# A change to a kernel

A Trainium2 kernel in raw Bass. Each change is traced through the code before it is run; then its result is given, and at the end why.

## The inputs

From the reference program:

~~~python
D_MODEL = 1024
BATCH = 1
SEQ = 256
DEPTH = 1
DEC_BATCH = 8
DEC_SEQ = 8
PAST_LEN = 2048
PAGE_SIZE = 128
MIX_WIDTH = D_MODEL
ATTN_WIDTH = MIX_WIDTH // 2
CONV_CH = MIX_WIDTH - ATTN_WIDTH
N_HEADS = 8
HEAD_DIM = ATTN_WIDTH // N_HEADS
MOBA_BLOCK = 256
MOBA_TOPK = 3
Q_CHUNK = 32
CONV_K = 31
GN_GROUPS = 8
D_FF = ((8 * D_MODEL // 3 + 255) // 256) * 256
DEEPNORM_ALPHA = (2.0 * DEPTH) ** 0.25
DEEPNORM_BETA = (8.0 * DEPTH) ** -0.25
LN_EPS = 1e-5
NEG_INF = -1e30
kernel_name = 'hymba_moba_conformer_macaron_decoder_step'
_drawn_inputs = setup_inputs
def setup_inputs(seed: int = 0) -> dict:
    key = jax.random.key(seed)
    ks = jax.random.split(key, 32)
    n_pages = PAST_LEN // PAGE_SIZE
    n_pool = (DEC_BATCH * n_pages * 5) // 4
    f32 = jnp.float32
    def nrm(k, shape, s):
        return jax.random.normal(k, shape, f32) * s
    w_in = nrm(ks[8], (DEPTH, D_MODEL, 3 * ATTN_WIDTH + 2 * CONV_CH), D_MODEL ** -0.5)
    w_in = w_in.at[:, :, 2 * ATTN_WIDTH:3 * ATTN_WIDTH].multiply(DEEPNORM_BETA)
    page_table = jax.random.permutation(ks[5], n_pool)[:DEC_BATCH * n_pages].reshape(DEC_BATCH, n_pages).astype(jnp.int32)
    return {
        'x_prompt': nrm(ks[0], (BATCH, SEQ, D_MODEL), 1.0),
        'x_sample': nrm(ks[1], (DEC_BATCH, DEC_SEQ, D_MODEL), 1.0),
        'cache_k': nrm(ks[2], (DEPTH, n_pool, N_HEADS, PAGE_SIZE, HEAD_DIM), 1.0),
        'cache_v': nrm(ks[3], (DEPTH, n_pool, N_HEADS, PAGE_SIZE, HEAD_DIM), 1.0),
        'state_conv': nrm(ks[4], (DEPTH, DEC_BATCH, CONV_K - 1, CONV_CH), 1.0),
        'page_table': page_table,
        'c_prompt': nrm(ks[6], (BATCH, D_MODEL), 1.0),
        'c_sample': nrm(ks[7], (DEC_BATCH, D_MODEL), 1.0),
        'w_ada': nrm(ks[9], (DEPTH, D_MODEL, 9 * D_MODEL), D_MODEL ** -0.5),
        'b_ada': nrm(ks[10], (DEPTH, 9 * D_MODEL), 0.02),
        'ffn1_wg': nrm(ks[11], (DEPTH, D_MODEL, D_FF), D_MODEL ** -0.5),
        'ffn1_wu': nrm(ks[12], (DEPTH, D_MODEL, D_FF), D_MODEL ** -0.5),
        'ffn1_wd': nrm(ks[13], (DEPTH, D_FF, D_MODEL), D_FF ** -0.5 * DEEPNORM_BETA),
        'w_in': w_in,
        'w_dw': nrm(ks[14], (DEPTH, CONV_K, CONV_CH), CONV_K ** -0.5),
        'b_dw': nrm(ks[15], (DEPTH, CONV_CH), 0.02),
        'gn_g': 1.0 + nrm(ks[16], (DEPTH, CONV_CH), 0.05),
        'gn_b': nrm(ks[17], (DEPTH, CONV_CH), 0.02),
        'beta_attn': 1.0 + nrm(ks[18], (DEPTH, ATTN_WIDTH), 0.05),
        'beta_conv': 1.0 + nrm(ks[19], (DEPTH, CONV_CH), 0.05),
        'w_out': nrm(ks[20], (DEPTH, MIX_WIDTH, D_MODEL), MIX_WIDTH ** -0.5 * DEEPNORM_BETA),
        'ffn2_wg': nrm(ks[21], (DEPTH, D_MODEL, D_FF), D_MODEL ** -0.5),
        'ffn2_wu': nrm(ks[22], (DEPTH, D_MODEL, D_FF), D_MODEL ** -0.5),
        'ffn2_wd': nrm(ks[23], (DEPTH, D_FF, D_MODEL), D_FF ** -0.5 * DEEPNORM_BETA),
        'ln_g': 1.0 + nrm(ks[24], (DEPTH, 3, D_MODEL), 0.05),
        'ln_b': nrm(ks[25], (DEPTH, 3, D_MODEL), 0.02),
    }
def setup_inputs(seed=0):
    import zlib
    import numpy as np
    out = dict(_drawn_inputs(seed))
    spreads = {}
    factors = {'b_dw': 8.0, 'gn_g': 7.606, 'gn_b': 22.089, 'beta_attn': 64.0, 'beta_conv': 8.0}
    for name, (base, spread) in spreads.items():
        noise = np.random.default_rng([zlib.crc32(name.encode()), seed]).standard_normal(out[name].shape)
        drawn = base * np.exp(spread * noise) if base else spread * noise
        out[name] = __import__('jax').numpy.asarray(drawn.astype(out[name].dtype))
    for name, factor in factors.items():
        out[name] = (out[name] * factor).astype(out[name].dtype)
    return out
~~~

## The kernel

This version passes the check below. Parts that the changes do not touch are left out, as marked.

~~~python
from contextlib import ExitStack
import numpy as np
import concourse.bass as bass
from concourse import mybir
F32 = mybir.dt.float32
F32R = mybir.dt.float32r
I32 = mybir.dt.int32
U32 = mybir.dt.uint32
ALU = mybir.AluOpType
ACT = mybir.ActivationFunctionType
AX = mybir.AxisListType.X
AXY = mybir.AxisListType.XY
P = 128
D = 1024
NCH = D // P
# ... lines 16 to 18 left out
T = SEQ + NS
# ... lines 20 to 33 left out
EPS = 1e-5
# ... lines 35 to 37 left out
UMAX = NCH * UC
# ... lines 39 to 41 left out
C_ID, C_SEL, C_LN, C_GN, C_REL = 0, P, P + 16, 2 * P + 16, 3 * P + 16
# ... lines 43 to 46 left out
C_M = C_RC + 8
C_EPS = C_M + 1
C_SUM = C_EPS + 1
C_SWAP = C_SUM + P
# ... lines 51 to 57 stand in the diff
    c[:, C_ID:C_ID + P] = np.eye(P)
    c[:, C_LN:C_LN + P] = 1.0 / D
    c[:, C_GN:C_GN + P] = (p[:, None] // 64 == p[None, :] // 64) / 64.0
    for at, q0, keys in ((0, 0, P), (P, P, 2 * P)):
# ... lines 62 to 70 left out
    key = np.arange(120) - 56
    ok = (key[None, :] >= 0) & (key[None, :] <= t[:, None]) & (r[:, None] == h[:, None] % 2)
    c[:, C_OWN:C_OWN + 120] = np.where(ok, m[:, None] * (key[None, :] - t[:, None]), NEG)
    c[:, C_IOTA:C_IOTA + 8] = np.arange(8)[None, :]
# ... lines 75 to 80 stand in the diff
        for r_ in range(2):
            at = C_TURN + QG * (2 * e + r_)
            c[:, at:at + QG] = ((h[:, None] == 2 * (col[None, :QG] // 8) + e) & (r[:, None] == r_) & (t[:, None] == col[None, :QG] % 8))
    c[:, C_GSUM:C_GSUM + 2] = (p[:, None] // 64 == np.arange(2)[None, :]) / 64.0
    c[:, C_GOUT:C_GOUT + P] = p[:, None] % QG == col[None, :] // 64
# ... lines 86 to 142 left out
def slot_before(phase, u):
    if phase[0] == WIN[0]:
        if u == 0:
            return -1
        return phase[0] + u - (2 if u == WIN[2] - 1 else 3)
    if phase[0] == WOUT[0]:
        return (WIN[0] + 9, WIN[0] + 8, WIN[0] + 6, WOUT[0])[u]
# ... lines 150 to 156 stand in the diff
        def sb(name, shape, dt=F32, stack=es):
            return stack.enter_context(nc.sbuf_tensor(name, shape, dt))
        def sem(name):
            return es.enter_context(nc.semaphore(name))
        bank = es.enter_context(nc.psum_tensor("bank", [P, 8, 512], F32))
        con = sb("con", [P, C_N])
        xT = sb("xT", [P, NCH, T])
        yT = sb("yT", [P, NCH, T])
        mh = sb("mh", [P, NCH, T], F32R)
        with ExitStack() as scope:
            s_even = sb("s_even", [P, NCH * T], F32, scope)
        ml = sb("ml", [P, NCH, T], F32R)
# ... lines 169 to 181 left out
        fold_g = sb("fold_g", [P, 2, NCH, 9])
        fold_b = sb("fold_b", [P, 2, NCH, 9])
        cT = sb("cT", [P, NCH, QG])
        pages = sb("pages", [1, DB * NPG], I32)
        tmp = sb("tmp", [P, 4, T])
# ... lines 187 to 194 left out
        with ExitStack() as scope:
            yrow = sb("yrow", [P, 3, D], F32, scope)
# ... lines 197 to 230 left out
        csam = tmp[:, :, :].rearrange("p a t -> p (a t)")[0:NS, 2 * T:2 * T + CC]
# ... lines 232 to 241 left out
        def kT_view(k, half):
            return kT[:, k % 2, 1024 * half:1024 * half + 1024].rearrange("p (x n q) -> p x q n", x=4, q=2)
        def bank_keys(half):
            return bank[:, 2 * half:2 * half + 2, :].rearrange("p b (x q n) -> p (b x) q n", x=2, q=2)
        ident = con[:, C_ID:C_ID + P]
        lnones = con[:, C_LN:C_LN + P]
        gnones = con[:, C_GN:C_GN + P]
        ld_c, c_t, ld_ident = sem("ld_c"), sem("c_t"), sem("ld_ident")
        ld_con, ld_par, ld_x, ld_pages, ld_state = sem("ld_con"), sem("ld_par"), sem("ld_x"), sem("ld_pages"), sem("ld_state")
        raw_in = [sem(f"raw_in{k}") for k in range(RING)]
        kv_in = [sem(f"kv_in{k}") for k in range(KV_RING)]
        w_hi, w_lo, w_used, ada_used = sem("w_hi"), sem("w_lo"), sem("w_used"), sem("ada_used")
        ada_in = [sem("ada_in0"), sem("ada_in1")]
        wo_in = [sem("wo_in0"), sem("wo_in1")]
        par_t, x_t, c_zero, c_silu, par_ready, x_in = (sem(n) for n in ("par_t", "x_t", "c_zero", "c_silu", "par_ready", "x_in"))
        ada_row, ada_t, ada_out = (sem(n) for n in ("ada_row", "ada_t", "ada_out"))
        m_ready, mh_ready, ml_ready, ax_ready, y_ready = (sem(n) for n in ("m_ready", "mh_ready", "ml_ready", "ax_ready", "y_ready"))
# ... lines 259 to 265 stand in the diff
        h_ready = [sem("h_ready1"), sem("h_ready2")]
        hh_ready = [sem("hh_ready1"), sem("hh_ready2")]
        hl_ready = [sem("hl_ready1"), sem("hl_ready2")]
        n_ready = sem("n_ready")
        dve_step, act_step, pool_step = sem("dve_step"), sem("act_step"), sem("pool_step")
        win_mm, sig_ready, glu_ready, u_out = (sem(n) for n in ("win_mm", "sig_ready", "glu_ready", "u_out"))
        tok_t, tok_out, st_t, st_in, gl_t, gl_out = (sem(n) for n in ("tok_t", "tok_out", "st_t", "st_in", "gl_t", "gl_out"))
        pad_ready, conv_ready = sem("pad_ready"), sem("conv_ready")
        ps_mm, ps_ready, pmax_ready, pexp, pp_ready, pp_t, pp_out, pv_mm, pv_out = (
            sem(n) for n in ("ps_mm", "ps_ready", "pmax_ready", "pexp", "pp_ready", "pp_t", "pp_out", "pv_mm", "pv_out"))
        q_zero, q_ready = sem("q_zero"), sem("q_ready")
        gs_copy, gsum_ready, gate_mm, nmax_ready, swap_mm, rsum_mm, ri_ready = (
            sem(n) for n in ("gs_copy", "gsum_ready", "gate_mm", "nmax_ready", "swap_mm", "rsum_mm", "ri_ready"))
        kt_ready, kt_low, kt_high, k_used, s_evac, own_ready, eb_ready, ex_ready, pt_ready, pt_evac, v_used, av_evac = (
            sem(n) for n in ("kt_ready", "kt_low", "kt_high", "k_used", "s_evac", "own_ready", "eb_ready", "ex_ready",
                             "pt_ready", "pt_evac", "v_used", "av_evac"))
        acc_ready, acc_evac, at_mm = sem("acc_ready"), sem("acc_evac"), sem("at_mm")
        conv_prompt, conv_sample = sem("conv_prompt"), sem("conv_sample")
        gm_mm, gc_ready, gq_ready, gv_mm, gs_ready, gx_ready, gy_ready = (
            sem(n) for n in ("gm_mm", "gc_ready", "gq_ready", "gv_mm", "gs_ready", "gx_ready", "gy_ready"))
        gr_ready, ge_mm = sem("gr_ready"), sem("ge_mm")
        ysum_step = sem("ysum_step")
        fold_step, fold_ready = sem("fold_step"), sem("fold_ready")
        out_t, out_row, stored = sem("out_t"), sem("out_row"), sem("stored")
        stored_early, stored_conv = sem("stored_early"), sem("stored_conv")
# ... lines 291 to 305 left out
        def page_numbers(b, engine=mybir.EngineType.SP):
            _, page = nc.values_load_multi_w_load_instructions(
# ... lines 308 to 310 left out
        def load_pages(eng, cache, kvi, page, xs=range(4)):
            slot = kv_raw(kvi)
            for x in xs:
                src = i["cache_" + cache][0][bass.ds(page[2 * x], 1)]
                if cache == "k":
                    eng.dma_start(slot[:, 512 * x:512 * x + 512], src.rearrange("a h (g r) d -> (a h g) (r d)", r=8)).then_inc(kv_in[kv_slot(kvi)], 16)
                else:
                    eng.dma_start(slot[x:P:4, :].rearrange("p (h f) -> p h f", h=NH),
                                  src.rearrange("a h (g r) d -> g (a h) (r d)", r=4)).then_inc(kv_in[kv_slot(kvi)], 16)
        @block.sync
        def _(sp):
            sp.dma_start(con[:, 0:C_LN], i["consts"][:, 0:C_LN]).then_inc(ld_ident, 16)
            def slot_of(phase, u):
                return (phase[1] + u) % RING
            def load(phase, u, src, size, wait):
# ... lines 326 to 328 left out
                sp.dma_start(raw[:, k, 0:size].rearrange("p (k c) -> p k c", c=UC), src).then_inc(raw_in[k], 16)
# ... lines 330 to 365 left out
            sp.dma_start(con[:, C_LN:C_N], i["consts"][:, C_LN:C_N]).then_inc(ld_con, 16)
# ... lines 367 to 414 left out
            for u in range(2, WOUT[2]):
                load(WOUT, u, cols(i["w_out"], slice(UC * u, UC * u + UC)), NCH * UC, (v_used, 24 + u - 1))
# ... lines 417 to 419 left out
            for n in range(6):
                half, tt = n // 3, n % 3
                w = P if tt < 2 else NS
                c = slice(512 * half, 512 * half + 512)
                sp.wait_ge(out_row, n + 1)
                dst = o["y_prompt"][0, P * tt:P * tt + P, c] if tt < 2 else o["y_sample"].rearrange("b t f -> (b t) f")[:, c]
                sp.dma_start(dst, yrow[0:w, tt, c]).then_inc(stored, 16)
# ... lines 427 to 430 left out
        def _(pool):
            def y_sums(n):
                for q in range(1, 4):
# ... lines 434 to 436 left out
                    pool.tensor_tensor(tmp[:, 3, :], yT[:, 0, :] if q == 1 else tmp[:, 3, :], yT[:, q, :], ALU.add).then_inc(ysum_step, 1)
            def late_sum(n, q):
# ... lines 439 to 443 left out
                pool.tensor_tensor(tmp[:, 3, :], yT[:, 4, :] if q == 5 else tmp[:, 3, :], yT[:, q, :], ALU.add).then_inc(ysum_step, 1)
            def square_sum(n, q):
                pool.wait_ge(sq_ready, 8 * n + q + 1)
                if q > 1:
                    pool.wait_ge(sqsum_step, 6 * n + q - 1)
                pool.tensor_tensor(tmp[:, 2, :], tmp[:, 0, :] if q == 1 else tmp[:, 2, :], tmp[:, q % 2, :], ALU.add).then_inc(sqsum_step, 1)
            def norm(n):
                y_sums(n)
                for q in range(1, 5):
                    square_sum(n, q)
                late_sum(n, 5)
# ... lines 455 to 464 stand in the diff
            pool.dma_start(prow[0:72, 0, :], i["b_ada"].rearrange("o (r f) -> (o r) f", f=P)).then_inc(ld_par, 16)
            pool.dma_start(prow[72:96, 0, :], i["ln_g"].rearrange("o j (r f) -> (o j r) f", f=P)).then_inc(ld_par, 16)
            pool.dma_start(prow[96:120, 0, :], i["ln_b"].rearrange("o j (r f) -> (o j r) f", f=P)).then_inc(ld_par, 16)
            for n, name in enumerate(("b_dw", "gn_g", "gn_b", "beta_attn", "beta_conv")):
# ... lines 469 to 474 left out
            for n in range(2):
                pool.tensor_tensor(fold_g[:, n], sc[:, n], par1[:, 72 + 8 * n:80 + 8 * n].unsqueeze(2).to_broadcast([P, 8, 9]), ALU.mult)
                ins = pool.tensor_tensor(fold_b[:, n], sc[:, n], par1[:, 96 + 8 * n:104 + 8 * n].unsqueeze(2).to_broadcast([P, 8, 9]), ALU.mult)
# ... lines 478 to 482 left out
            pool.tensor_scalar(par1[:, 72:88], par1[:, 72:88], ALPHA, None, ALU.mult)
            pool.tensor_scalar(par1[:, 96:112], par1[:, 96:112], ALPHA, None, ALU.mult).then_inc(fold_ready, 1)
# ... lines 485 to 492 left out
            for c in range(1, NCC):
                pool.wait_ge(glu_ready, c + 1)
                acc_c = yT[:, NCC + c, :]
                sam = cbuf[:, c, ST + SEQ:CB].rearrange("p (b k) -> p b k", b=DB)
                for k in range(TAPS):
                    w = dwT[:, NCC * k + c:NCC * k + c + 1]
                    to = acc_c if k == 0 else tmp[:, k % 2, :]
                    more = (par2[:, c:c + 1], ALU.mult, ALU.add) if k == 0 else (None, ALU.mult)
# ... lines 501 to 512 left out
        def _(act):
            def hi(phase, u, size=NCH * UC, more=0):
# ... lines 515 to 528 left out
                act.copy(wh(slot_w(phase, u))[:, 0:size], landed(phase, u)[:, 0:size]).then_inc(w_hi, 1)
# ... lines 530 to 536 left out
            def ada_rows(a, a_, b=4):
# ... lines 538 to 540 left out
                act.copy(rows[:, a_ % 2, :], bank[:, b + a_ % 2, 0:UC]).then_inc(ada_row, 1)
            def split_m(u):
                for n in mod_chunks(u):
                    act.wait_ge(m_ready, n + 1)
                    act.copy(mh[:, n, :], yT[:, n, :]).then_inc(mh_ready, 1)
            for u in range(ADA0):
                ada_rows(u, u)
                if u == X_AT:
                    for n in range(6):
                        act.wait_ge(x_t, n + 1)
                        tt, half = n // 2, n % 2
                        w = P if tt < 2 else NS
                        act.copy(xT[:, 4 * half:4 * half + 4, P * tt:P * tt + w],
# ... lines 554 to 558 left out
            def up(ffn, phase, down):
                gr, sr, hr, hhr = g_ready[ffn], silu_ready[ffn], h_ready[ffn], hh_ready[ffn]
                def body(pair, pair_):
# ... lines 562 to 567 left out
                    for cc in range(2):
# ... lines 569 to 574 left out
                        act.activation(tmp[:, cc, :], bank[:, cc, 0:T], ACT.Silu).then_inc(sr, 1)
# ... lines 576 to 579 left out
                    for cc in range(2):
                        act.wait_ge(hr, 2 * pair + cc + 1)
                        act.copy(hh[:, bass.ds(2 * pair + cc, 1), :].rearrange("p a t -> p (a t)"), tmp[:, 2 + cc, :]).then_inc(hhr, 1)
# ... lines 583 to 585 left out
            def square(n, q):
# ... lines 587 to 592 left out
                act.activation(tmp[:, q % 2, :], yT[:, q, :], ACT.Square).then_inc(sq_ready, 1)
# ... lines 594 to 605 left out
                        square(n, 4)
                        square(n, 5)
            def norm(n, first, meanwhile=lambda: None):
                act.wait_ge(ld_con, 16)
# ... lines 610 to 622 stand in the diff
                        act.wait_ge(m_ready, 8 * (1 + n) + q + 1)
                        act.copy(mh[:, q, :], uT[:, q, :]).then_inc(mh_ready, 1)
                    elif q % 2:
                        continue
                    act.wait_ge(xn_ready, 8 * n + q + 1)
                    act.activation(xT[:, q, :], yT[:, q, :], ACT.Identity, scale=par1[:, 72 + 8 * n + q:73 + 8 * n + q],
                                   bias=par1[:, 96 + 8 * n + q:97 + 8 * n + q]).then_inc(x_ready, 1)
# ... lines 630 to 632 left out
            def tokens_out(e):
# ... lines 634 to 636 left out
                act.copy(tok[:, :, f:f + 256], bank[:, 4, :].rearrange("p (g c) -> p g c", g=2)).then_inc(tok_out, 1)
                act.wait_ge(tok_t, 2 * e + 2)
                act.copy(sam[:, f:f + 256], bank[0:NS, 5, 0:256]).then_inc(tok_out, 1)
            def queries_spread():
                act.wait_ge(u_out, 12)
                act.wait_ge(q_zero, 2)
                for e in range(2):
                    act.copy(qo[64 * e:64 * e + 64, :, :, 24 * e:24 * e + DT].rearrange("p b m t -> p m b t"),
                             uT[64 * e:64 * e + 64, 0:NHP, SEQ:T].rearrange("p m (b t) -> p m b t", b=DB))
                for r in range(2):
                    for e in range(2):
                        at = 16 * e + 8 * r
                        ins = act.copy(qb[64 * r:64 * r + 64, :, :, :].rearrange("p b (m e) c -> p m e b c", e=2)[:, :, e, :, at:at + DT],
                                       uT[64 * e:64 * e + 64, 0:NHP, SEQ:T].rearrange("p m (b t) -> p m b t", b=DB))
                ins.then_inc(q_ready, 1)
            def glu_rows():
                act.wait_ge(gl_t, 1)
                act.copy(cout, bank[0:ST, 6, :]).then_inc(gl_out, 1)
                act.wait_ge(gl_t, 2)
                act.copy(csam, bank[0:NS, 7, :]).then_inc(gl_out, 1)
            def prompt_exp(h):
                act.wait_ge(pmax_ready, h + 1)
                for q, (a, b) in enumerate(((0, P), (P, 3 * P))):
                    ins = act.activation(ps_[:, h % 3, a:b], ps_[:, h % 3, a:b], ACT.Exp, bias=pm[:, h % 3, q:q + 1],
                                         accum_out=pz[:, h % 3, q:q + 1])
                ins.then_inc(pexp, 1)
            def prompt_turned(h):
# ... lines 664 to 666 left out
                act.copy(ppT[:, h % 2, :], bank[:, 7, 0:384]).then_inc(pp_out, 1)
            def prompt_out(m):
                act.wait_ge(pv_mm, 2 * m + 2)
                act.copy(yT[:, m, 0:SEQ], bank[:, 5, 256:512]).then_inc(pv_out, 1)
            for u, b in enumerate(WIN_ORDER):
                for cc in range(2):
# ... lines 673 to 675 left out
                    src = bank[:, 2 * (u % 2) + cc, 0:T]
                    if c >= 16:
                        act.activation(yT[:, c - 16, :], src, ACT.Sigmoid).then_inc(sig_ready, 1)
                    elif c < 4:
                        act.mul(uT[:, c, :], src, HD ** -0.5).then_inc(u_out, 1)
                    elif c < 12:
                        act.copy(uT[:, c, :], src).then_inc(u_out, 1)
# ... lines 683 to 715 left out
            def keys_low(j, between={}):
# ... lines 717 to 721 left out
                for k in range(8):
# ... lines 723 to 728 left out
                    act.copy(kT_view(k, 0), bank_keys(0)).then_inc(kt_low, 1)
# ... lines 730 to 747 left out
            def probs_turned(j):
                for r in range(4):
                    act.wait_ge(pt_ready, 5 * j + r + 1)
                    act.copy(pT[:, 512 * r:512 * r + 512], bank[:, 4 + r % 2, :]).then_inc(pt_evac, 1)
                act.wait_ge(pt_ready, 5 * j + 5)
                act.copy(po[:, :], bank[0:NS, 6, 0:2 * P]).then_inc(pt_evac, 1)
# ... lines 754 to 757 left out
            def group_squares():
                act.wait_ge(stored_conv, 16 * DB)
                for c in range(NCC):
                    act.wait_ge(gc_ready, c + 1)
                    act.activation(tmp[:, c, :], yT[:, NCC + c, :], ACT.Square).then_inc(gq_ready, 1)
# ... lines 763 to 777 left out
            act.activation(tmp[:, 0, :], bank[:, 0, 0:T], ACT.Sqrt, bias=con[:, C_EPS:C_EPS + 1]).then_inc(gs_ready, 1)
            hi(WOUT, 0)
            act.wait_ge(ge_mm, NCC)
            for c in range(NCC):
                act.wait_ge(gx_ready, c + 1)
                act.activation(tmp[:, c, :], yT[:, NCC + c, :], ACT.Silu, scale=par2[:, 4 + c:5 + c], bias=par2[:, 8 + c:9 + c]).then_inc(gy_ready, 1)
                act.wait_ge(gy_ready, c + 1)
                act.mul(mh[:, NCC + c, :], tmp[:, c, :], par2[:, 16 + c:17 + c]).then_inc(mh_ready, 1)
# ... lines 786 to 790 left out
            for c in range(NHP):
                act.mul(mh[:, c, :], yT[:, c, :], par2[:, 12 + c:13 + c]).then_inc(mh_ready, 1)
# ... lines 793 to 803 left out
        def _(dve):
            step = [0]
            def link(ins):
                ins.then_inc(dve_step, 1)
                step[0] = step[0] + 1
                dve.wait_ge(dve_step, step[0])
            def lo(phase, u, size=NCH * UC, more=0):
# ... lines 811 to 815 left out
                dve.tensor_tensor(wl(slot_w(phase, u))[:, 0:size], landed(phase, u)[:, 0:size], wh(slot_w(phase, u))[:, 0:size].bitcast(F32),
                                  ALU.subtract).then_inc(w_lo, 1)
# ... lines 818 to 827 left out
            def ada_turn(a, a_, b=6):
                dve.wait_ge(ada_t, a + 1)
                at = 2 * (ADA_ORDER[a] if isinstance(a, int) and a < len(ADA_ORDER) else a)
                dve.tensor_tensor(adaT[:, bass.ds(at, 2), :], bank[:, b + a_ % 2, 0:18].rearrange("p (c r) -> p c r", c=2),
                                  par1[:, bass.ds(at, 2)].unsqueeze(2).to_broadcast([P, 2, 9]), ALU.add).then_inc(ada_out, 1)
            def half_gate(sub):
                g = adaT[:, (3 * sub + 2) * NCH:(3 * sub + 3) * NCH, :]
                link(dve.tensor_scalar(g, g, 0.5, None, ALU.mult))
            def samples(ap):
                return ap[:, SEQ:T].rearrange("p (b t) -> p b t", b=DB)
            def vec(sub, kind, n):
                return adaT[:, (3 * sub + kind) * NCH + n, :]
            def per_seq(v):
                return v[:, 1:9].unsqueeze(2).to_broadcast([P, DB, DT])
            def modulate(sub, n):
                x, y = xT[:, n, :], yT[:, n, :]
                sc, sh = vec(sub, 1, n), vec(sub, 0, n)
                dve.tensor_scalar(y[:, 0:SEQ], x[:, 0:SEQ], sc[:, 0:1], sh[:, 0:1], ALU.mult, ALU.add)
                link(dve.tensor_tensor(samples(y), samples(x), per_seq(sc), ALU.mult))
                dve.tensor_tensor(samples(y), samples(y), per_seq(sh), ALU.add).then_inc(m_ready, 1)
            def low(n, count, src=yT):
                dve.wait_ge(mh_ready, count)
                dve.tensor_tensor(ml[:, n, :], src[:, n, :], mh[:, n, :].bitcast(F32), ALU.subtract).then_inc(ml_ready, 1)
            def add_residual(sub, n, src, ready):
                dve.wait_ge(*ready)
                g = vec(sub, 2, n)
                dve.scalar_tensor_tensor(yT[:, n, 0:SEQ], src[:, 0:SEQ], g[:, 0:1], xT[:, n, 0:SEQ], ALU.mult, ALU.add)
                link(dve.tensor_tensor(samples(yT[:, n, :]), samples(src), per_seq(g), ALU.mult))
                dve.tensor_tensor(samples(yT[:, n, :]), samples(yT[:, n, :]), samples(xT[:, n, :]), ALU.add).then_inc(y_ready, 1)
            def up(ffn, phase, down):
                sr, ur, hr, hhr, hlr = silu_ready[ffn], u_ready[ffn], h_ready[ffn], hh_ready[ffn], hl_ready[ffn]
                def body(pair, pair_):
# ... lines 860 to 868 left out
                    for cc in range(2):
# ... lines 870 to 873 left out
                        dve.tensor_tensor(tmp[:, 2 + cc, :], bank[:, 2 + cc, 0:T], tmp[:, cc, :], ALU.mult).then_inc(hr, 1)
# ... lines 875 to 877 left out
                    for cc in range(2):
                        dve.wait_ge(hhr, 2 * pair + cc + 1)
                        f = bass.ds(2 * pair + cc, 1)
                        dve.tensor_tensor(hl[:, f, :].rearrange("p a t -> p (a t)"), tmp[:, 2 + cc, :],
                                          hh[:, f, :].rearrange("p a t -> p (a t)").bitcast(F32), ALU.subtract).then_inc(hlr, 1)
                up_pairs(dve, body)
            def shift(n):
                sums = bank[:, NORM_BANKS[n][0]:NORM_BANKS[n][0] + 1, 0:T].to_broadcast([P, 2, T])
                dve.wait_ge(shift_ready, n + 1)
                for q in (2, 3):
                    x = xT[:, 2 * q:2 * q + 2, :]
                    dve.scalar_tensor_tensor(x, sums, -2.0, x, ALU.mult, ALU.add).then_inc(xs_ready, 1)
                for q in (0, 1):
                    y = yT[:, 2 * q:2 * q + 2, :]
                    dve.scalar_tensor_tensor(y, sums, -2.0, y, ALU.mult, ALU.add).then_inc(yc_ready, 1)
                dve.wait_ge(xs_ready, 2 * n + 2)
            def down(sub, phase, nxt, n0):
                dve.wait_ge(*((ax_ready, 1) if sub == 0 else (x_ready, 16)))
# ... lines 896 to 909 stand in the diff
                            add_residual(sub, n, bank[:, 4 + 2 * (nb % 2) + cc, :],
                                         (n_ready, n0 + nb + 1) if cc == 0 else (w_used, phase[0] + u + 1))
# ... lines 912 to 934 stand in the diff
                        scale(q + 1)
                    if n < 2:
                        dve.wait_ge(xn_ready, 8 * n + q + 1)
                        y, m = yT[:, q, :], uT[:, q, :]
                        g, b = fold_g[:, n, q, :], fold_b[:, n, q, :]
                        dve.tensor_scalar(m[:, 0:SEQ], y[:, 0:SEQ], g[:, 0:1], b[:, 0:1], ALU.mult, ALU.add)
                        link(dve.tensor_tensor(samples(m), samples(y), per_seq(g), ALU.mult))
# ... lines 942 to 944 left out
                    elif q % 2:
                        dve.wait_ge(xn_ready, 8 * n + q + 1)
                        dve.tensor_scalar(xT[:, q, :], yT[:, q, :], par1[:, 72 + 8 * n + q:73 + 8 * n + q],
                                          par1[:, 96 + 8 * n + q:97 + 8 * n + q], ALU.mult, ALU.add).then_inc(xd_ready, 1)
# ... lines 949 to 971 left out
            def conv_taps(first, last):
                sum_c = yT[:, NCC, :]
                for k in range(first, last):
                    sam = cbuf[:, 0, ST + SEQ:CB].rearrange("p (b k) -> p b k", b=DB)[:, :, k:k + DT]
                    w = dwT[:, NCC * k:NCC * k + 1]
                    if k == 0:
                        dve.tensor_scalar(sum_c[:, 0:SEQ], cbuf[:, 0, k:k + SEQ], w, par2[:, 0:1], ALU.mult, ALU.add).then_inc(conv_prompt, 1)
                        dve.tensor_scalar(samples(sum_c), sam, w, par2[:, 0:1], ALU.mult, ALU.add).then_inc(conv_sample, 1)
                    else:
                        dve.wait_ge(conv_prompt, k)
                        dve.scalar_tensor_tensor(sum_c[:, 0:SEQ], cbuf[:, 0, k:k + SEQ], w, sum_c[:, 0:SEQ], ALU.mult, ALU.add).then_inc(conv_prompt, 1)
                        dve.wait_ge(conv_sample, k)
                        dve.scalar_tensor_tensor(samples(sum_c), sam, w, samples(sum_c), ALU.mult, ALU.add).then_inc(conv_sample, 1)
            def prompt_scores(h):
# ... lines 986 to 989 left out
                dve.scalar_tensor_tensor(sc, con[:, C_REL:C_REL + 384], 2.0 ** -(h + 1), bank[:, 6, 0:384], ALU.mult, ALU.add).then_inc(ps_ready, 1)
# ... lines 991 to 993 left out
            def prompt_probs(h):
                dve.wait_ge(pexp, h + 1)
                link(dve.reciprocal(pr[:, h % 3, :], pz[:, h % 3, :]))
                dve.tensor_scalar(ps_[:, h % 3, 0:P], ps_[:, h % 3, 0:P], pr[:, h % 3, 0:1], None, ALU.mult)
                dve.tensor_scalar(ps_[:, h % 3, P:3 * P], ps_[:, h % 3, P:3 * P], pr[:, h % 3, 1:2], None, ALU.mult).then_inc(pp_ready, 1)
            lo(WIN, 2)
            for u, b in enumerate(WIN_ORDER):
                for cc in range(2):
# ... lines 1002 to 1006 left out
                    if win_kind(u) == 1:
# ... lines 1008 to 1010 left out
                        src = bank[:, 2 * (u % 2) + cc, :]
                        dve.tensor_tensor(cbuf[:, c, ST:ST + SEQ], src[:, 0:SEQ], yT[:, c, 0:SEQ], ALU.mult)
                        dve.tensor_tensor(cbuf[:, c, ST + SEQ:CB].rearrange("p (b k) -> p b k", b=DB)[:, :, ST:SB],
                                          samples(src), samples(yT[:, c, :]), ALU.mult).then_inc(glu_ready, 1)
# ... lines 1015 to 1023 left out
            def score_chunk(j, g):
# ... lines 1025 to 1032 left out
                dve.scalar_tensor_tensor(sc, con[:, C_POS:C_POS + 512], con[:, C_M:C_M + 1], sbk, ALU.mult, ALU.add).then_inc(s_evac, 1)
# ... lines 1034 to 1076 left out
            def blocks_added(j, b2):
                for g in range(2):
                    sc = s_two[j % 2][:, b2, 512 * g:512 * g + 512].rearrange("p (m x) -> p m x", x=4)
                    dve.tensor_tensor(sc, sc, ebase[:, b2, 4 * g:4 * g + 4].unsqueeze(1).to_broadcast([P, P, 4]), ALU.add)
# ... lines 1081 to 1083 left out
            def sums_ready(j):
                dve.wait_ge(rsum_mm, j + 1)
                dve.reciprocal(ri[:, j % 2, :], bank[:, 6, 320:322]).then_inc(ri_ready, 1)
# ... lines 1087 to 1095 left out
            for j in range(1, 4):
# ... lines 1097 to 1104 left out
                if j == 3:
                    for c in range(NCC):
                        dve.wait_ge(gm_mm, c + 1)
                        y = yT[:, NCC + c, :]
                        dve.tensor_tensor(y, y, bank[:, c, 0:T], ALU.subtract).then_inc(gc_ready, 1)
# ... lines 1110 to 1113 left out
            dve.reciprocal(tmp[:, 1, :], tmp[:, 0, :]).then_inc(gr_ready, 1)
            for c in range(NCC):
                dve.wait_ge(ge_mm, c + 1)
                y = yT[:, NCC + c, :]
                dve.tensor_tensor(y, y, bank[:, c, 0:T], ALU.mult).then_inc(gx_ready, 1)
            def low_mix(n, src, at):
                c = MIX_ORDER[n]
                dve.wait_ge(mh_ready, 16 + n + 1)
                dve.scalar_tensor_tensor(ml[:, c, :], src, par2[:, at:at + 1], mh[:, c, :].bitcast(F32), ALU.mult, ALU.subtract).then_inc(ml_ready, 1)
            lo(WOUT, 0)
            for c in range(NCC):
                low_mix(c, tmp[:, c, :], 16 + c)
            lo(WOUT, 1)
            for c in range(NHP):
                low_mix(NCC + c, yT[:, c, :], 12 + c)
            dve.wait_ge(x_ready, 8)
            for u in range(WOUT[2]):
                lo(*((WOUT, u + 2) if u < 2 else (UP2, u - 2)))
                if u == 2:
                    shift(1)
# ... lines 1134 to 1137 left out
            up(1, UP2, DN2)
            down(2, DN2, None, 8)
            norm(2)
            for n in range(6):
# ... lines 1142 to 1148 stand in the diff
            pe.wait_ge(ld_c, 32)
            pe.transpose(bank[:, 0, 384:456], prow[0:72, 3, :], ident[0:72, 0:72]).then_inc(c_t, 1)
            def turn_params():
                pe.wait_ge(ld_par, 16 * 9)
                pe.transpose(bank[:, 1, 0:120], prow[0:120, 0, :], ident[0:120, 0:120])
                pe.transpose(bank[:, 1, 128:148], prow[0:20, 1, :], ident[0:20, 0:20])
                pe.transpose(bank[:, 1, 256:380], prow[0:TAPS * NCC, 2, :], ident[0:124, 0:124]).then_inc(par_t, 1)
            def turn_x():
                pe.wait_ge(ld_x, 32)
                pe.wait_ge(par_ready, 2)
                for n in range(6):
                    tt, half = n // 2, n % 2
                    w = P if tt < 2 else NS
                    if n >= 4:
                        pe.wait_ge(x_in, n - 3)
                    for c in range(4):
                        ins = pe.transpose(bank[:, n % 4, P * c:P * c + w], xrow[0:w, tt, 512 * half + P * c:512 * half + P * c + P], ident[0:w, 0:w])
                    ins.then_inc(x_t, 1)
            def ada_turn(a, a_, b=6):
# ... lines 1168 to 1170 left out
                for cc in range(2):
                    ins = pe.matmul(bank[:, b + a_ % 2, 9 * cc:9 * cc + 9], rows[:, a_ % 2, P * cc:P * cc + P], con[:, C_SEL:C_SEL + 9],
                                    start=True, stop=True)
                ins.then_inc(ada_t, 1)
            def ada_product(a, a_, src, arrived, b=4):
# ... lines 1176 to 1178 left out
                for kk in range(NCH):
                    g = QG * (kk % 4)
                    ins = pe.matmul(bank[g:g + QG, b + a_ % 2, 0:UC], cT[:, kk, :], src[:, UC * kk:UC * kk + UC], start=kk < 4, stop=kk >= 4)
# ... lines 1182 to 1216 left out
            def up(ffn, phase, ml0):
                gr, sr, ur, hr = g_ready[ffn], silu_ready[ffn], u_ready[ffn], h_ready[ffn]
                def body(pair, pair_):
                    if pair_ == 0 and ffn == 1:
                        pe.wait_ge(w_lo, phase[0] + 2)
                        products([(2 * x + cc, slot_w(phase, x), cc, ((gr, ur)[x], w_used)[cc]) for x in range(2) for cc in range(2)],
                                 m_parts(range(NCH)), lambda n: pe.wait_ge(ml_ready, ml0 + n + 1))
                        return
                    for x in range(2):
                        u, u_ = 2 * pair + x, 2 * pair_ + x
                        pe.wait_ge(w_lo, phase[0] + u + 1)
                        if pair_ == 0 and x == 0:
                            products([(cc, slot_w(phase, u_), cc, (gr, w_used)[cc]) for cc in range(2)],
                                     m_parts(range(NCH)), lambda n: pe.wait_ge(ml_ready, ml0 + n + 1))
                        for cc in range(2):
                            if pair_:
                                pe.wait_ge((sr, hr)[x], 2 * pair + cc - 1)
                            if pair_ or x:
                                ins = product(2 * x + cc, slot_w(phase, u_), cc, m_parts(range(NCH)))
# ... lines 1236 to 1243 left out
            def shift(n):
                pe.wait_ge(ld_con, 16)
                pe.wait_ge(ysum_step, 5 * n + 3)
                pe.matmul(bank[:, NORM_BANKS[n][0], 0:T], lnones, tmp[:, 3, :], start=True, stop=True).then_inc(shift_ready, 1)
            def down(ffn, phase, n0):
# ... lines 1249 to 1251 left out
                for u in range(phase[2]):
# ... lines 1253 to 1260 left out
                    for cc in range(2):
                        if nb >= 2 and third == 0:
                            pe.wait_ge(y_ready, n0 + 2 * (nb - 2) + cc + 1)
                        ready = (lambda n: pe.wait_ge(hlr, 8 * third + n + 1)) if nb == 0 and cc == 0 else None
                        parts = [(kk, hh[:, 8 * third + kk, :], hl[:, 8 * third + kk, :]) for kk in range(DN_CHUNKS[third])]
                        ins = product(4 + 2 * (nb % 2) + cc, slot_w(phase, u), cc, parts, start=third == 0, stop=third == 2, ready=ready)
                        if cc:
# ... lines 1268 to 1274 stand in the diff
            def keep_clock(b, count):
# ... lines 1276 to 1290 stand in the diff
            pe.wait_ge(ld_con, 16)
            norm(0)
            pe.wait_ge(w_lo, WIN[0] + 2)
            products([(2 * u + cc, slot_w(WIN, u), cc, (win_mm, w_used)[cc]) for u in range(2) for cc in range(2)],
                     m_parts(range(NCH)), lambda n: pe.wait_ge(ml_ready, 8 + n + 1))
            def evacuated(u, cc):
                return ((u_out, glu_ready, sig_ready)[win_kind(u)], win_count(u, cc))
            def turn_state():
                pe.wait_ge(ld_state, 32)
                for g in range(2):
                    for c in range(NCC):
                        ins = pe.transpose(bank[:, 4 + g, 120 * c:120 * c + 120], strow[:, g, P * c:P * c + P], ident[0:120, 0:120])
                    ins.then_inc(st_t, 1)
            def turn_tokens(e):
# ... lines 1305 to 1312 left out
                for pg in range(2):
                    for c in range(2):
                        ins = pe.transpose(bank[:, 4, 256 * pg + P * c:256 * pg + P * c + P], uT[:, at + c, P * pg:P * pg + P], ident)
                ins.then_inc(tok_t, 1)
                for c in range(2):
                    ins = pe.transpose(bank[0:NS, 5, P * c:P * c + P], uT[:, at + c, SEQ:T], ident)
                ins.then_inc(tok_t, 1)
            def turn_glu():
                pe.wait_ge(glu_ready, NCC)
                pe.wait_ge(ps_ready, NH)
                for c in range(NCC):
                    ins = pe.transpose(bank[0:ST, 6, P * c:P * c + P], cbuf[:, c, SEQ:SEQ + ST], ident)
# ... lines 1325 to 1327 left out
                for c in range(NCC):
                    ins = pe.transpose(bank[0:NS, 7, P * c:P * c + P], gsam[:, c, :], ident)
# ... lines 1330 to 1337 left out
            def prompt_turn(h):
# ... lines 1339 to 1341 left out
                for n in range(3):
                    ins = pe.transpose(bank[:, 7, P * n:P * n + P], ps_[:, h % 3, P * n:P * n + P], ident)
# ... lines 1344 to 1376 left out
            def turn_keys(j, k, half):
                n, slot = 8 * j + k, kv_raw(keys_at(j, k))
                if n:
                    pe.wait_ge(kt_high if half else kt_low, n)
# ... lines 1381 to 1427 left out
            def parities(ready, count, matrix, at, src, n, done):
                pe.wait_ge(ready, count)
                pe.matmul(bank[:, 6, at:at + n], con[:, matrix:matrix + P], src, start=True, stop=True).then_inc(done, 1)
# ... lines 1431 to 1504 left out
            def group_means():
# ... lines 1506 to 1508 left out
                for c in range(NCC):
                    pe.matmul(bank[:, c, 0:T], gnones, yT[:, NCC + c, :], start=True, stop=True).then_inc(gm_mm, 1)
            def group_variances():
                for c in range(NCC):
                    pe.wait_ge(gq_ready, c + 1)
                    ins = pe.matmul(bank[QG * c:QG * c + QG, 0, 0:T], con[:, C_GSUM:C_GSUM + QG], tmp[:, c, :], start=True, stop=True)
                ins.then_inc(gv_mm, 1)
            def group_scales():
                pe.wait_ge(gr_ready, 1)
                for c in range(NCC):
                    pe.matmul(bank[:, c, 0:T], con[QG * c:QG * c + QG, C_GOUT:C_GOUT + P], tmp[QG * c:QG * c + QG, 1, :],
# ... lines 1520 to 1533 left out
            for u in range(2, WOUT[2]):
                pe.wait_ge(w_lo, WOUT[0] + u + 1)
                for cc in range(2):
# ... lines 1537 to 1539 left out
                    if u == 2 and cc == 0:
                        shift(1)
            norm(1)
            up(1, UP2, 24)
            down(1, DN2, 16)
            norm(2)
# ... lines 1546 to 1555 stand in the diff
        "ffn2_wg", "ffn2_wu", "ffn2_wd", "ln_g", "ln_b"]
_OUTS = [("y_prompt", (1, SEQ, D)), ("y_sample", (DB, DT, D)), ("k_prompt_new", (1, 1, SEQ // PAGE, NH, PAGE, HD)),
         ("v_prompt_new", (1, 1, SEQ // PAGE, NH, PAGE, HD)), ("conv_prompt_new", (1, 1, ST, CC)),
         ("k_sample_new", (1, DB, NH, DT, HD)), ("v_sample_new", (1, DB, NH, DT, HD)), ("conv_sample_new", (1, DB, ST, CC))]
def kernel(**inputs):
# ... lines 1561 to 1563 left out
    arrays, ins, outs = {}, {}, {}
# ... lines 1565 to 1567 left out
        ins[name] = nc.dram_tensor(f"in_{name}", a.shape, mybir.dt.from_np(a.dtype), kind="ExternalInput").ap()
# ... lines 1569 to 1572 left out
    return tuple(r.results[0][f"out_{name}"] for name, _ in _OUTS)
~~~

## The check

Each version is built for the chip and then run in the instruction-level simulator with its race detector on. The run must end, and the outputs must be finite and agree with the reference within bounds. A version can fail by a data race, a semaphore race, a deadlock, NaN or inf, wrong values, a read of memory that it has not written, or a refusal by the build. The simulator fills memory that was never written with NaN and refuses most reads of bytes that still belong to an earlier tile.

## Change 1, to the kernel above

~~~diff
--- before.py
+++ after.py
@@ -51,7 +51,8 @@
 C_TURN = C_SWAP + P
 C_GSUM = C_TURN + P
 C_GOUT = C_GSUM + QG
-C_N = C_GOUT + P
+C_EPSQ = C_GOUT + P
+C_N = C_EPSQ + 1
 def constants():
     c = np.zeros((P, C_N), np.float32)
     p = np.arange(P)
@@ -75,6 +76,7 @@
     c[:, C_RC:C_RC + 8] = m[:, None] * (BLK * np.arange(8)[None, :] - PAST + (r - t)[:, None])
     c[:, C_M] = m
     c[:, C_EPS] = EPS
+    c[:, C_EPSQ] = EPS / 256
     c[:, C_SUM:C_SUM + P] = (h[:, None] == h[None, :]) & (t[:, None] == t[None, :])
     c[:, C_SWAP:C_SWAP + P] = (h[:, None] == h[None, :]) & (t[:, None] == t[None, :]) & (r[:, None] != r[None, :])
     for e in range(2):
@@ -150,7 +152,9 @@
     if phase[0] == UP2[0] and u < 4:
         return (WOUT[0] + 1, WOUT[0] + 2, WOUT[0] + 3, UP2[0])[u]
     return phase[0] + u - SLOTS
-NORM_BANKS = ((6, 4, 5), (4, 5, 6), (6, 4, 5))
+NORM_BANKS = ((6, 4, 5, 6, 5), (4, 5, 6, 7, 4), (6, 4, 5, 6, 5))
+OUT_BANKS = (0, 1, 2, 3, 6, 4)
+HG, NSPREAD = 64, T // 2
 def build(nc, i, o):
     es = ExitStack()
     with es:
@@ -259,7 +263,8 @@
         shift_ready, xs_ready, mean_ready, yc_ready, sq_ready, sqsum_step, var_ready, std_ready, xn_ready, x_ready = (
             sem(n) for n in ("shift_ready", "xs_ready", "mean_ready", "yc_ready", "sq_ready", "sqsum_step", "var_ready", "std_ready",
                              "xn_ready", "x_ready"))
-        rest_ready, dsq_ready, vd_ready, yd_ready, pd_ready, xd_ready = (sem(n) for n in ("rest_ready", "dsq_ready", "vd_ready", "yd_ready", "pd_ready", "xd_ready"))
+        rest_ready, dsq_ready, vd_ready, yd_ready, nr_ready, spread_mm, xd_ready = (
+            sem(n) for n in ("rest_ready", "dsq_ready", "vd_ready", "yd_ready", "nr_ready", "spread_mm", "xd_ready"))
         g_ready = [sem("g_ready1"), sem("g_ready2")]
         silu_ready = [sem("silu_ready1"), sem("silu_ready2")]
         u_ready = [sem("u_ready1"), sem("u_ready2")]
@@ -455,10 +460,6 @@
                 square_sum(n, 5)
                 late_sum(n, 6)
                 square_sum(n, 6)
-                pool.wait_ge(rest_ready, n + 1)
-                pool.wait_ge(sq_ready, 8 * n + 8)
-                for q in range(4, NCH):
-                    pool.tensor_tensor(yT[:, q, :], yT[:, q, :], tmp[:, 3, :], ALU.subtract).then_inc(pd_ready, 1)
             def scale_x():
                 pool.wait_ge(h_ready[0], 2)
                 pool.tensor_scalar(xT[:, :, :], xT[:, :, :], ALPHA, None, ALU.mult).then_inc(ax_ready, 1)
@@ -610,13 +611,11 @@
                 act.activation(warm[:, :], con[:, C_EPS:C_EPS + 1], ACT.Sqrt)
                 for q in range(first, NCH):
                     square(n, q)
-                act.wait_ge(mean_ready, n + 1)
+                act.wait_ge(rest_ready, n + 1)
                 act.wait_ge(sqsum_step, 6 * n + 6)
-                act.copy(tmp[:, 3, :], bank[:, NORM_BANKS[n][1], 0:T]).then_inc(rest_ready, 1)
-                act.wait_ge(rest_ready, n + 1)
-                act.activation(tmp[:, 0, :], tmp[:, 3, :], ACT.Square).then_inc(dsq_ready, 1)
+                act.activation(tmp[:, 0, 0:NSPREAD], bank[:, NORM_BANKS[n][2], 0:NSPREAD], ACT.Square).then_inc(dsq_ready, 1)
                 act.wait_ge(vd_ready, n + 1)
-                act.activation(tmp[:, 0, :], tmp[:, 0, :], ACT.Sqrt, bias=con[:, C_EPS:C_EPS + 1]).then_inc(std_ready, 1)
+                act.activation(tmp[:, 0, 0:NSPREAD], tmp[:, 0, 0:NSPREAD], ACT.Sqrt, scale=16.0 ** -2, bias=con[:, C_EPSQ:C_EPSQ + 1]).then_inc(std_ready, 1)
                 meanwhile()
                 for q in range(NCH):
                     if n < 2:
@@ -896,14 +895,14 @@
                 for u in range(phase[2]):
                     nb, third = down_unit(u)
                     last = u == phase[2] - 1
+                    if u == 7:
+                        shift(sub)
                     if u + SLOTS < phase[2]:
                         lo_down(phase, u + SLOTS)
                     elif nxt is not None and not last:
                         lo(nxt, u + SLOTS - phase[2])
                     if phase is DN1 and u % 2 == 0:
                         ada_turn(down_ada(u), down_ada(u), b=2)
-                    if u == 6:
-                        shift(sub)
                     if third == 2:
                         for cc in range(2):
                             n = 2 * nb + cc
@@ -912,23 +911,29 @@
                             if nxt is not None and last and cc == 0:
                                 lo(nxt, u + SLOTS - phase[2])
             def norm(n):
-                d = tmp[:, 3:4, :].to_broadcast([P, 2, T])
+                d = bank[:, NORM_BANKS[n][1]:NORM_BANKS[n][1] + 1, 0:T].to_broadcast([P, 2, T])
+                scales = bank[:, NORM_BANKS[n][4]:NORM_BANKS[n][4] + 3:2, 0:NSPREAD]
+                small = (tmp[:, 0, 0:NSPREAD], tmp[:, 1, 0:NSPREAD])
                 def centre(q):
                     y = yT[:, 2 * q:2 * q + 2, :]
                     dve.tensor_tensor(y, y, d, ALU.subtract).then_inc(yd_ready, 1)
-                dve.wait_ge(rest_ready, n + 1)
-                centre(0)
                 dve.wait_ge(var_ready, n + 1)
                 dve.wait_ge(dsq_ready, n + 1)
-                dve.tensor_tensor(tmp[:, 0, :], bank[:, NORM_BANKS[n][2], 0:T], tmp[:, 0, :], ALU.subtract).then_inc(vd_ready, 1)
+                dve.tensor_tensor(small[0], bank[:, NORM_BANKS[n][3], 0:NSPREAD], small[0], ALU.subtract).then_inc(vd_ready, 1)
+                dve.wait_ge(mean_ready, n + 1)
+                centre(0)
+                dve.wait_ge(std_ready, n + 1)
+                dve.reciprocal(small[1], small[0]).then_inc(nr_ready, 1)
                 centre(1)
-                dve.wait_ge(std_ready, n + 1)
-                link(dve.reciprocal(tmp[:, 1, :], tmp[:, 0, :]))
+                dve.wait_ge(spread_mm, 2 * n + 2)
                 dve.wait_ge(fold_ready, 2)
                 def scale(q):
                     y = yT[:, q, :]
-                    dve.wait_ge(*((yd_ready, 2 * n + q // 2 + 1) if q < 4 else (pd_ready, 4 * n + q - 3)))
-                    dve.tensor_tensor(y, y, tmp[:, 1, :], ALU.mult).then_inc(xn_ready, 1)
+                    if q in (3, 5):
+                        centre(q // 2 + 1)
+                    dve.wait_ge(yd_ready, 4 * n + q // 2 + 1)
+                    y = y.rearrange("p (g t) -> p g t", g=2)
+                    dve.tensor_tensor(y, y, scales, ALU.mult).then_inc(xn_ready, 1)
                 scale(0)
                 for q in range(NCH):
                     if q + 1 < NCH:
@@ -1142,7 +1147,7 @@
                 dve.wait_ge(out_t, n + 1)
                 half, tt = n // 3, n % 3
                 w = P if tt < 2 else NS
-                dve.tensor_copy(yrow[0:w, tt, 512 * half:512 * half + 512], bank[0:w, 2 + n, :]).then_inc(out_row, 1)
+                dve.tensor_copy(yrow[0:w, tt, 512 * half:512 * half + 512], bank[0:w, OUT_BANKS[n], :]).then_inc(out_row, 1)
         @block.tensor
         def _(pe):
             pe.wait_ge(ld_ident, 16)
@@ -1268,7 +1273,7 @@
                             ins.then_inc(w_used, 1)
                         elif third == 2:
                             ins.then_inc(n_ready, 1)
-                        if u == 6 and cc == 0:
+                        if u == 7 and cc == 0:
                             shift(2 * ffn)
                     if ffn == 0 and u % 2 == 0:
                         ada_turn(down_ada(u), down_ada(u), b=2)
@@ -1276,15 +1281,27 @@
                 for _ in range(count):
                     pe.matmul(bank[:, b, 0:T], lnones, con[:, C_REL:C_REL + T], start=True, stop=True)
             def norm(n):
-                _, d, e = NORM_BANKS[n]
+                _, full, rest, sq, out = NORM_BANKS[n]
+                def spread(b, src, start):
+                    for g in range(2):
+                        ins = pe.matmul(bank[HG * g:HG * g + HG, b, 0:NSPREAD], lnones[:, 0:HG], src[:, NSPREAD * g:NSPREAD * g + NSPREAD],
+                                        start=start, stop=not start)
+                    return ins
                 pe.wait_ge(ysum_step, 5 * n + 5)
-                pe.matmul(bank[:, d, 0:T], lnones, tmp[:, 3, :], start=True, stop=False)
+                pe.matmul(bank[:, full, 0:T], lnones, tmp[:, 3, :], start=True, stop=False)
+                spread(rest, tmp[:, 3, :], True)
                 pe.wait_ge(sqsum_step, 6 * n + 6)
-                pe.matmul(bank[:, e, 0:T], lnones, tmp[:, 2, :], start=True, stop=False)
+                spread(sq, tmp[:, 2, :], True)
                 pe.wait_ge(y_ready, 8 * n + 8)
-                pe.matmul(bank[:, d, 0:T], lnones, yT[:, 7, :], start=False, stop=True).then_inc(mean_ready, 1)
+                spread(rest, yT[:, 7, :], False).then_inc(rest_ready, 1)
+                pe.matmul(bank[:, full, 0:T], lnones, yT[:, 7, :], start=False, stop=True).then_inc(mean_ready, 1)
                 pe.wait_ge(sq_ready, 8 * n + 8)
-                pe.matmul(bank[:, e, 0:T], lnones, tmp[:, 1, :], start=False, stop=True).then_inc(var_ready, 1)
+                spread(sq, tmp[:, 1, :], False).then_inc(var_ready, 1)
+                keep_clock(2, 3)
+                pe.wait_ge(nr_ready, n + 1)
+                for g in range(2):
+                    pe.matmul(bank[:, out + 2 * g, 0:NSPREAD], lnones[HG * g:HG * g + HG, :], tmp[HG * g:HG * g + HG, 1, 0:NSPREAD],
+                              start=True, stop=True).then_inc(spread_mm, 1)
                 keep_clock(2, 10)
             up(0, UP1, 0)
             down(0, DN1, 0)
@@ -1546,10 +1563,12 @@
             for n in range(6):
                 half, tt = n // 3, n % 3
                 w = P if tt < 2 else NS
+                if n == 5:
+                    pe.wait_ge(yd_ready, 12)
                 for c in range(4):
                     if tt == 0:
                         pe.wait_ge(*((xd_ready, 2 * half + c // 2 + 1) if c % 2 else (x_ready, 16 + 2 * half + c // 2 + 1)))
-                    ins = pe.transpose(bank[0:w, 2 + n, P * c:P * c + P], xT[:, 4 * half + c, P * tt:P * tt + w], ident)
+                    ins = pe.transpose(bank[0:w, OUT_BANKS[n], P * c:P * c + P], xT[:, 4 * half + c, P * tt:P * tt + w], ident)
                 ins.then_inc(out_t, 1)
 _INS = ["x_prompt", "x_sample", "cache_k", "cache_v", "state_conv", "page_table", "c_prompt", "c_sample", "w_ada", "b_ada",
         "ffn1_wg", "ffn1_wu", "ffn1_wd", "w_in", "w_dw", "b_dw", "gn_g", "gn_b", "beta_attn", "beta_conv", "w_out",
~~~

### Trace

1. Hunks in order:
 - Constants: column C_EPSQ = EPS/256, C_N grows by 1.
 - NORM_BANKS gets five entries (shift, full, rest, sq, out); OUT_BANKS, HG = 64, NSPREAD = T // 2 are new.
 - Semaphores: pd_ready goes; nr_ready and spread_mm arrive.
 - Pool norm: its centring of chunks 4 to 7 goes, with its two waits.
 - ACT norm: the copy into tmp[:,3] goes; Square and Sqrt run on tmp[:,0,0:160].
 - DVE down: shift moves from the end of u=6 to the start of u=7.
 - DVE norm: centres from PSUM, scales from two PSUM banks.
 - DVE tail: OUT_BANKS.
 - PE down: shift at u=7.
 - PE norm: spread matmuls, a wait on nr_ready, two broadcast matmuls.
 - PE tail: OUT_BANKS and a wait on yd_ready 12.

2. Sizes and arithmetic. T = 256 + 64 = 320, so NSPREAD = 160. `spread` puts tokens 160g to 160g+159 on partitions 64g to 64g+63. ACT forms sqrt(var/256 + EPS/256) = std/16, and the reciprocal is 16/std. The broadcast matmul sums 64 equal rows times 1/1024, that is 1/16, giving 1/std. `y.rearrange("p (g t) -> p g t", g=2)` matches the column split, and `bank[:, out:out+3:2]` selects banks out and out+2, the two that PE writes. The values agree.

3. Accumulation flags. `spread(rest, ..., True)` issues two start matmuls in one bank. Could the second clear the first's bits? The Trainium skill's PSUM page states that clearing covers the bank times the written 32-partition quadrants; g=0 writes quadrants 0 and 1, g=1 writes 2 and 3. The later `start=False` pair adds correctly. The broadcast pair uses row tiles 0 and 64, but in separate banks (5 and 7, or 4 and 6), so the row-tile conflict in one bank does not arise.

4. Banks at n=0 and n=2: shift 6, full 4, rest 5, sq 6, out 5 and 7. Down units use banks 4, 5 for even nb and 6, 7 for odd nb. Full and rest start after ysum_step 5n+5, whose last addition is chunk 6, so the residuals of chunks 4 and 5 have read banks 4 and 5. Sq starts after sqsum_step 6n+6, whose last term is the square of chunk 6; bank 6 was read for it, and the shift's readers came earlier on DVE. Bank 7 is read for chunk 7 and written only after `y_ready, 8 * n + 8`. Rest in bank 5 is read by ACT before dsq_ready, and out reuses it after nr_ready, which follows dsq, vd and std. These orders close.

5. Banks at n=1: shift 4, full 5, rest 6, sq 7, out 4 and 6. Does bank 7 still hold a WOUT product for chunk 7 when sq starts, before `y_ready 16`? The WOUT bank expressions are left out. Bank 4 takes the shift in the middle of unit 2, which suggests the last units are outside 4 to 7, but bank 7 is not printed. This remains the residual uncertainty. Out in bank 6 follows the ACT read of rest, as in step 4.

6. Moved shift, u=7 (nb=2, third 1, banks 4 and 5). PE writes bank 6 after ysum_step 5n+3, that is after chunk 3's residual, so nb=1 has left bank 6. Can PE at u=9 overwrite bank 6 before DVE has read it? Down prefetches nxt units through u + SLOTS - 12, and `lo(WIN, 2)` follows, so SLOTS is 2. DVE at u=7 runs shift first and then lo_down(9), whose w_lo increment PE needs for unit 9. That placement orders it.

7. Does the later shift make a cycle? DVE at u=7 waits for shift_ready, which needs PE unit 7, which needs lo(7), issued by DVE at u=5. ACT's squares wait on yc_ready; their place among ACT's hi calls is left out, but the old shift stood after lo_down(8) and so needed hi(8). The new one needs only hi(7). No new cycle appears.

8. Norm handshake for n=0. PE: rest_ready 1, mean_ready 1, var_ready 1, keep_clock on bank 2, wait nr_ready 1. ACT: rest_ready 1 and sqsum 6, Square, dsq_ready 1, wait vd_ready 1. DVE: var and dsq, vd_ready 1, mean, centre(0), std_ready 1, reciprocal, nr_ready 1, centre(1), spread_mm 2. Each wait has its producer earlier on the other queues. At n=2 the thresholds are 3, 3, 3 and spread_mm 6, matching two increments per norm.

9. tmp hazards. ACT overwrites tmp[:,0] after sqsum_step 6n+6, the last Pool reader of that row. The DVE reciprocal overwrites tmp[:,1] after var_ready, which follows the sq matmuls that read tmp[:,1]. PE reads the reciprocal after nr_ready. tmp[:,3] now has only PE as reader in this part, ended by mean_ready.

10. Centre and scale. centre(0) and (1) come first, centre(2) before scale(3), centre(3) before scale(5). scale(4) waits 4n+3, scale(6) waits 4n+4; four increments per norm fit. centre(3) rewrites yT[7], which PE and ACT read; mean_ready and var_ready, already waited on, cover both. Pool's removed waits protected only its own subtraction. Each DVE instruction takes one PSUM tensor input, as the PSUM page requires.

11. Readers of PSUM after norm. DVE now reads banks 4, 5, 7 through scale(7). After norm(0), could turn_state write bank 4 or 5 too early? The WIN products first wait ml_ready for all eight chunks, which descends from every xn_ready. UP2 does the same at n=1. keep_clock on bank 2 runs after y_ready 8n+8, so DVE's bank 2 ada turn at u=8 is over.

12. Tail. OUT_BANKS are 0, 1, 2, 3, 6, 4; bank 2 follows keep_clock on the same engine. Bank 6 (n=4) was last read by vd, long before. Bank 4 (n=5) is read by four centres per norm, and `pe.wait_ge(yd_ready, 12)` is exactly the third norm's last. DVE copies the same OUT_BANKS entry that PE fills.

13. C_EPSQ lies in C_LN:C_N, loaded under ld_con, for which ACT's norm waits first. Growth is 4 bytes per partition.

14. Forecast: no fault is found. The riskiest printed access is PE's unit 9 write of bank 6 after DVE's shift, closed by shift standing before lo_down(9). Bank 7 at n=1 is the remaining unprinted doubt, so a pass is expected.

Verdict before the run: it passes the check (chance of passing: 83 in 100).

### Result

The version passed the check.

## Why change 1 passed

A near version failed with a data race:

~~~text
PsumBankConflict: PSUM bank conflict (core 0): PE WRITE(bank) and the earlier DVE READ(bank) both use PSUM bank 4, partitions 0-31, and nothing orders them: the earlier instruction is DVE instruction #741 and engine PE is only synchronized with DVE instructions through #740.
Prior Instruction I-5626 : DVE TensorTensor out=[dt.float32@yT_set+1920:[[2560, 128], [1, 640]]] in=[dt.float32@yT_set+1920:[[2560, 128], [1, 640]], dt.float32@bank_set+2048:[[4096, 128], [0, 2], [1, 320]]] op=AluOpType.subtract  update:S[yd_ready]++1
[cut]
~~~

From that version to this one:

~~~diff
--- before.py
+++ after.py
@@ -77,5 +77,5 @@
     c[:, C_M] = m
     c[:, C_EPS] = EPS
-    c[:, C_EPSQ] = EPS / 4096
+    c[:, C_EPSQ] = EPS / 256
     c[:, C_SUM:C_SUM + P] = (h[:, None] == h[None, :]) & (t[:, None] == t[None, :])
     c[:, C_SWAP:C_SWAP + P] = (h[:, None] == h[None, :]) & (t[:, None] == t[None, :]) & (r[:, None] != r[None, :])
@@ -154,4 +154,5 @@
     return phase[0] + u - SLOTS
 NORM_BANKS = ((6, 4, 5, 6, 5), (4, 5, 6, 7, 4), (6, 4, 5, 6, 5))
+OUT_BANKS = (0, 1, 2, 3, 6, 4)
 HG, NSPREAD = 64, T // 2
 def build(nc, i, o):
@@ -615,5 +616,5 @@
                 act.activation(tmp[:, 0, 0:NSPREAD], bank[:, NORM_BANKS[n][2], 0:NSPREAD], ACT.Square).then_inc(dsq_ready, 1)
                 act.wait_ge(vd_ready, n + 1)
-                act.activation(tmp[:, 0, 0:NSPREAD], tmp[:, 0, 0:NSPREAD], ACT.Sqrt, scale=HG ** -2.0, bias=con[:, C_EPSQ:C_EPSQ + 1]).then_inc(std_ready, 1)
+                act.activation(tmp[:, 0, 0:NSPREAD], tmp[:, 0, 0:NSPREAD], ACT.Sqrt, scale=16.0 ** -2, bias=con[:, C_EPSQ:C_EPSQ + 1]).then_inc(std_ready, 1)
                 meanwhile()
                 for q in range(NCH):
@@ -1147,5 +1148,5 @@
                 half, tt = n // 3, n % 3
                 w = P if tt < 2 else NS
-                dve.tensor_copy(yrow[0:w, tt, 512 * half:512 * half + 512], bank[0:w, 2 + n, :]).then_inc(out_row, 1)
+                dve.tensor_copy(yrow[0:w, tt, 512 * half:512 * half + 512], bank[0:w, OUT_BANKS[n], :]).then_inc(out_row, 1)
         @block.tensor
         def _(pe):
@@ -1563,8 +1564,10 @@
                 half, tt = n // 3, n % 3
                 w = P if tt < 2 else NS
+                if n == 5:
+                    pe.wait_ge(yd_ready, 12)
                 for c in range(4):
                     if tt == 0:
                         pe.wait_ge(*((xd_ready, 2 * half + c // 2 + 1) if c % 2 else (x_ready, 16 + 2 * half + c // 2 + 1)))
-                    ins = pe.transpose(bank[0:w, 2 + n, P * c:P * c + P], xT[:, 4 * half + c, P * tt:P * tt + w], ident)
+                    ins = pe.transpose(bank[0:w, OUT_BANKS[n], P * c:P * c + P], xT[:, 4 * half + c, P * tt:P * tt + w], ident)
                 ins.then_inc(out_t, 1)
 _INS = ["x_prompt", "x_sample", "cache_k", "cache_v", "state_conv", "page_table", "c_prompt", "c_sample", "w_ada", "b_ada",
~~~

The break could come most easily at the tail, because `centre` now reads its mean from PSUM: in the third norm `NORM_BANKS[2][1]` is bank 4.

In the near version transpose n wrote bank `2 + n`, so n=2 wrote bank 4. Only n=0 and n=3 wait. At n=0 the largest DVE count is `xd_ready` 2, for chunk 3. That chunk's `xd_ready` instruction is issued before `scale(5)`, whose first act is `centre(3)`. The message fits. `yT_set+1920` is 3 × 640, so DVE #741 is `centre(3)`; `bank_set+2048` is 4 × 512, bank 4; PE is synchronized only through #740, one instruction short. The PE instruction is cut; the tail's lines are the only PE code that differs in the version that passed, and there only n=2 wrote bank 4, so it is the n=2 transpose.

`OUT_BANKS` now sends n=2 to bank 2 and leaves bank 4 to n=5. There `pe.wait_ge(yd_ready, 12)` names the last centring. The n=3 wait for `xd_ready` 4 already lies behind `centre(3)`, so the move is the main cure.

In the old kernel `centre` read an SBUF copy, `tmp[:, 3:4, :]`.

The deciding rule is the message's: an unordered PE write and DVE read of one bank and partitions. The Trainium skill's PSUM page makes the same overlap a hardware collision.

The trace in hindsight. The forecast was right. Step 12 decided it: it checked bank 4 at n=5 against `yd_ready` 12. It did not note that n=3's wait for `xd_ready` 4 already orders that write. Step 12 is false in "Bank 4 (n=5) is read by four centres per norm": norm 1 centres from bank 5, so only norms 0 and 2 read bank 4 this way.

Step 2's arithmetic holds: 16/std times 64/1024 gives 1/std. Step 7 is false in "The new one needs only hi(7)": DVE issues lo_down(8) at u=6, before the moved shift at u=7, so the shift still stands behind lo_down(8) as the old one did. Steps 5 and 7 rested on left-out lines, the WOUT banks and the place of ACT's squares; the pass settles both for the simulator.

To carry over. When an operand moves from an SBUF copy to a PSUM bank, find the next matmul or transpose that writes that bank and check that its wait covers the last read, not merely an earlier instruction of the same engine.
